# A change to a kernel

A Trainium2 kernel in raw Bass. Each change is traced through the code before it is run; then its result is given, and at the end why.

## The inputs

From the reference program:

~~~python
D_MODEL = 1024
BATCH = 1
SEQ = 1024
DEPTH = 1
HEAD_DIM = 64
ATTN_GROUPS = ((128, 1), (512, 4), (2048, 16))
HEADS_PER_GROUP = 4
N_ATTN_HEADS = HEADS_PER_GROUP * len(ATTN_GROUPS)
ATTN_WIDTH = N_ATTN_HEADS * HEAD_DIM
ATTN_OUT_WIDTH = HEADS_PER_GROUP * HEAD_DIM
LRU_WIDTH = D_MODEL
LRU_BLOCKS = 16
LRU_BLOCK_WIDTH = LRU_WIDTH // LRU_BLOCKS
LRU_C = 8.0
CONV_WIDTH = 4
N_EXPERTS = 16
CAPACITY_FACTOR = 2
EXPERT_FF = 2 * D_MODEL
ROPE_THETA = 10000.0
NORM_EPS = 1e-6
NEG_INF = -1e30
IN_WIDTH = 3 * ATTN_WIDTH + 2 * LRU_WIDTH + 2 * D_MODEL
IN_SPLITS = (ATTN_WIDTH, 2 * ATTN_WIDTH, 3 * ATTN_WIDTH, 3 * ATTN_WIDTH + LRU_WIDTH,
             3 * ATTN_WIDTH + 2 * LRU_WIDTH, 3 * ATTN_WIDTH + 2 * LRU_WIDTH + D_MODEL)
kernel_name = 'hybrid_dilated_attn_rglru_ec_moe_block'
~~~

The reference program's inputs, by name, type and shape:

~~~text
x: float32 [1, 1024, 1024]
c: float32 [1, 1024]
positions: int32 [1, 1024]
w_ada: float32 [1, 1024, 6144]
b_ada: float32 [1, 6144]
norm1_w: float32 [1, 1024]
w_in: float32 [1, 1024, 6400]
q_norm_w: float32 [1, 12, 64]
k_norm_w: float32 [1, 12, 64]
conv_w: float32 [1, 4, 1, 1024]
conv_b: float32 [1, 1024]
lru_w_a: float32 [1, 2, 16, 64, 64]
lru_b_a: float32 [1, 2, 1024]
lru_w_x: float32 [1, 2, 16, 64, 64]
lru_b_x: float32 [1, 2, 1024]
lru_lambda: float32 [1, 2, 1024]
w_attn_branch: float32 [1, 256, 1024]
w_lru_branch: float32 [1, 1024, 1024]
w_out: float32 [1, 1024, 1024]
norm2_w: float32 [1, 1024]
w_router: float32 [1, 1024, 16]
w_gate: float32 [1, 16, 1024, 2048]
w_up: float32 [1, 16, 1024, 2048]
w_down: float32 [1, 16, 2048, 1024]
~~~

## The kernel

This version passes the check below. Parts that the changes do not touch are left out, as marked.

~~~python
from contextlib import ExitStack
import numpy as np
import concourse.bass as bass
from concourse import mybir
P = 128
F32 = mybir.dt.float32
F32R = mybir.dt.float32r
I32 = mybir.dt.int32
U32 = mybir.dt.uint32
ALU = mybir.AluOpType
ACT = mybir.ActivationFunctionType
AX = mybir.AxisListType
D = 1024
T = 1024
KC = D // P
TT = T // P
HALF = 512
HD = 64
GROUPS = 3
ROWS = 32
SLOTS = 4
AW = GROUPS * SLOTS * HD
QK_CHUNKS = AW // P
# ... lines 24 to 28 left out
UNIT = 256
# ... lines 30 to 37 left out
V0_TILES = TT + 1
CONV = 4
# ... lines 40 to 57 stand in the diff
B_END = 88
def constants():
    c = np.zeros((P, C_END), np.float32)
# ... lines 61 to 66 stand in the diff
    far = NEG
    y = np.arange(WINDOW)
    c[:, C_M0:C_M1] = np.where(np.abs(y[None] - HD - p[:, None]) <= 64, 0.0, far)
# ... lines 70 to 75 left out
    c[:, C_TO0:C_TO12] = meet
# ... lines 77 to 95 stand in the diff
        plan += [("ga", n, "dve"), ("gl", n, "dve"), ("attn", n, "pe")]
    plan += [("out", n, "dve") for n in range(4)]
    return plan
class Build:
    def __init__(self, nc, ctx, dram):
        self.nc, self.ctx, self.dram = nc, ctx, dram
        self.plan = fetch_plan()
# ... lines 103 to 121 left out
        self.ada_read = self.sem("ada_read")
        self.raw_pe = self.sem("raw_pe")
        self.hi_ready = self.sem("hi_ready")
        self.split_ready = self.sem("split_ready")
        self.pair_done = self.sem("pair_done")
# ... lines 127 to 131 left out
        self.hi = self.sb("hi_ring", [P, 2, D], F32R, ctx)
        self.lo = self.sb("lo_ring", [P, 2, D], F32R, ctx)
    def sb(self, name, shape, dt=F32, ctx=None):
        return (ctx or self.ctx).enter_context(self.nc.sbuf_tensor(name, shape, dt))
    def ps(self, name, shape, ctx):
        return ctx.enter_context(self.nc.psum_tensor(name, shape, F32))
    def sem(self, name):
        return self.ctx.enter_context(self.nc.semaphore(name))
    def source(self, kind, n):
        d = self.dram
        w_in = d["w_in"][0].rearrange("(c p) n -> p c n", p=P)
# ... lines 143 to 149 stand in the diff
            return [w_in[:, :, start + n * P:start + (n + 1) * P] for start in (IN_XR, IN_YR)]
        if kind == "vv":
            return w_in[:, 4 * n:4 * n + 4, IN_V + UNIT:IN_V + 3 * UNIT]
# ... lines 153 to 160 left out
    def unit(self, kind, n):
        s = self.order[(kind, n)] % RAW
        if kind == "out":
            return self.raw[:, s, :].rearrange("p (c n) -> p c n", c=2)
        if kind in ("lru", "vv"):
            return self.raw[:, s, :].rearrange("p (c n) -> p c n", c=4)
        c = 2 if kind == "attn" else KC
        return self.raw[:, s, 0:c * UNIT].rearrange("p (c n) -> p c n", c=c)
    def fetch_until(self, sp, kind, n):
        self.fetch_count(sp, min(self.order[(kind, n)] + RAW + 1, len(self.plan)))
# ... lines 171 to 190 left out
    def arrived(self, eng, kind, n):
        u = self.order[(kind, n)]
        fetches = sum(2 if k == "xy" else 1 for k, _, _ in self.plan[u % RAW:u + 1:RAW])
        eng.wait_ge(self.raw_in[u % RAW], 16 * fetches)
    def item(self, kind, n, i):
        raw = self.unit(kind, n)
        if kind == "xy":
            s = self.order[(kind, n)] % RAW
            return self.raw[:, s, i * D:(i + 1) * D].rearrange("p (c n) -> p c n", c=KC)
        if kind == "v":
            return raw[:, 4 * i:4 * i + 4, :]
        if kind in ("lru", "vv"):
            return raw[:, 2 * i:2 * i + 2, :]
        if kind == "out":
            return raw[:, i, :]
        return raw[:, :, i * P:(i + 1) * P]
    def shaped(self, ring, kind, slot):
        if kind == "v":
            return ring[:, slot, :].rearrange("p (c n) -> p c n", c=4)
        if kind in ("lru", "vv"):
            return ring[:, slot, :].rearrange("p (c n) -> p c n", c=2)
        if kind == "out":
            return ring[:, slot, :]
        return ring[:, slot, :].rearrange("p (c n) -> p c n", c=KC)
    def split_high(self, act, kind, n, i):
        k = self.items[(kind, n)] + i
        if (kind, n) == ("vv", 2):
            n = 0
        self.arrived(act, kind, n)
        if k >= 2:
            act.wait_ge(self.pair_done, k - 1)
        self.nc.scalar.activation(self.shaped(self.hi, kind, k % 2), self.item(kind, n, i),
                                  ACT.Copy).then_inc(self.hi_ready, 1)
    def split_low(self, dve, kind, n, i):
        k = self.items[(kind, n)] + i
        if (kind, n) == ("vv", 2):
            n = 0
        dve.wait_ge(self.hi_ready, k + 1)
        self.nc.vector.tensor_tensor(self.shaped(self.lo, kind, k % 2), self.item(kind, n, i),
                                     self.shaped(self.hi, kind, k % 2).bitcast(F32),
                                     ALU.subtract).then_inc(self.split_ready, 1)
    def project(self, out2, kind, n, i, moving_hi, moving_lo, halves=(0, 1)):
        k = self.items[(kind, n)] + i
        self.nc.tensor.wait_ge(self.split_ready, k + 1)
        whi, wlo = (self.shaped(r, kind, k % 2) for r in (self.hi, self.lo))
        for half in halves:
# ... lines 237 to 242 left out
        if 1 in halves:
            last.then_inc(self.pair_done, 1)
        return last
class Chain:
    def __init__(self, eng, sem):
        self.eng, self.sem, self.n = eng, sem, 0
    def __call__(self, instruction):
        instruction.then_inc(self.sem, 1)
        self.n += 1
        self.eng.wait_ge(self.sem, self.n)
def out_high(b, act, g, n):
    b.arrived(act, "out", n)
    b.nc.scalar.activation(g.h_hi[:, 2 * n:2 * n + 2, :], b.unit("out", n), ACT.Copy).then_inc(b.out_hi, 1)
def out_low(b, dve, g, n):
# ... lines 257 to 262 stand in the diff
        dve.wait_ge(acc_free, u - 1)
    w = b.unit("ada", u)
    a = acc[:, u % 2, :]
# ... lines 266 to 271 left out
    ins.then_inc(b.ada_read, 1)
# ... lines 273 to 426 stand in the diff
    n_spread = 2 * n_qk
    vv_steps = [(r, m, t) for r in range(2) for m in ((0, 1, 2, 3) if r == 0 else (2, 3, 4, 5)) for t in range(4)]
    vv_last = (3, 5)
    with ExitStack() as ctx:
        pos_in, folded, trig = b.sem("pos_in"), b.sem("folded"), b.sem("trig")
        sq_ready, sum_done, swap_in = b.sem("sq_ready"), b.sem("head_sums"), b.sem("swap_in")
        rot_read, rotated = b.sem("rot_read"), b.sem("qk_rotated")
# ... lines 434 to 439 stand in the diff
        head_rows = b.sb("head_rows", [2 * ROWS, n_heads, HD], F32R, ctx)
        spare = g.v[:, 0:6 * T].rearrange("p (s n) -> p s n", n=T)
# ... lines 442 to 453 stand in the diff
        vv_item = lambda m: b.items[("vv", m // 2)] + m % 2
        vv_chunk = lambda m: 2 * (m % 4)
        item = lambda j: b.items[("qk", j // 2)] + j % 2
        place = g.qk
        stored = lambda j: place(j) if j % QK_CHUNKS < 2 else place(j).rearrange("p (c u a) -> p a u c", c=4, u=2)
        natural = lambda j, ap: ap if j % QK_CHUNKS < 2 else ap.rearrange("p (a u c) -> p a u c", u=2, c=4)
        halves = [slice(0, HALF), slice(HALF, T)]
# ... lines 461 to 476 stand in the diff
            nc.scalar.activation(cos[:, :], cos[:, :], ACT.Sin, scale=-1.0,
                                 bias=const[:, C_PI2:C_PI2 + 1]).then_inc(trig, 1)
            for j in range(n_qk):
                act.wait_ge(b.pair_done, item(j) + 1)
# ... lines 481 to 485 left out
                nc.scalar.activation(square[:, :], proj_out(j), ACT.Square).then_inc(sq_ready, 1)
                nc.scalar.activation(raw_qk[:, j % 2, :], proj_out(j), ACT.Identity,
                                     scale=par_a[:, w:w + 1]).then_inc(sq_ready, 1)
# ... lines 489 to 504 left out
            for t in range(V0_TILES):
                act.wait_ge(v_ps, t + 1)
                nc.scalar.activation(g.v0[:, t, :], ps_a[:, t % 4, 0:UNIT], ACT.Copy).then_inc(v_read, 1)
                if t == lag - 4:
                    act.wait_ge(inverted, 1)
                    nc.scalar.activation(r_split[0:ROWS, :], rstd[:, :], ACT.Copy).then_inc(rstd_hi, 1)
# ... lines 511 to 514 left out
            for t in range(4):
                act.wait_ge(v_ps, V0_TILES + t + 1)
                nc.scalar.activation(g.v12[:, t, :], ps_a[:, t, :], ACT.Copy).then_inc(v_read, 1)
            for i in range(2):
                b.split_high(act, "vv", 2, i)
# ... lines 520 to 547 stand in the diff
                nc.vector.tensor_tensor(rot[:, :], swapped[:, :], sin[:, :], ALU.mult).then_inc(rot_read, 1)
                chain(nc.vector.tensor_tensor(raw, raw, cos[:, :], ALU.mult))
# ... lines 550 to 561 stand in the diff
            nc.vector.reciprocal(rstd[:, :], rstd[:, :]).then_inc(inverted, 1)
            dve.wait_ge(rstd_hi, 3)
            nc.vector.tensor_tensor(r_split[ROWS:2 * ROWS, :], rstd[:, :], r_split[0:ROWS, :].bitcast(F32), ALU.subtract).then_inc(rstd_lo, 1)
            dve.wait_ge(rotated, n_qk)
            def normalise(m):
                j, h = divmod(m, 2)
                dve.wait_ge(spread_ps, m + 1)
                qk, by = place(j)[:, halves[h]], spread[m % 3]
                if j % QK_CHUNKS >= 2:
                    qk = place(j).rearrange("p (c u a) -> p c u a", c=4, u=2)[:, :, :, HD * h:HD * h + HD]
                    by = by.rearrange("p (a u c) -> p c u a", u=2, c=4)
                nc.vector.tensor_tensor(qk, qk, by, ALU.mult).then_inc(normalised, 1)
# ... lines 574 to 587 left out
            dve.wait_ge(g.acc_free, 24)
            chain(nc.vector.tensor_tensor(mod[:, 16:48], ps_mod[:, 16:48], par_a[:, A_BADA + 16:A_BADA + 48],
                                          ALU.add))
            nc.vector.scalar_tensor_tensor(out=mod[:, 32:40], in0=mod[:, 32:40], scalar=1.0,
                                           in1=par_a[:, A_N2:A_N2 + 8], op0=ALU.add,
                                           op1=ALU.mult).then_inc(mod_ready, 1)
        @block.tensor
        def _(pe):
            def head_sums(j):
                pe.wait_ge(sq_ready, 2 * j + 1)
                at = C_SEL + ROWS - 2 - 2 * j
                for h in range(2):
# ... lines 600 to 610 stand in the diff
            def spread_one(m):
# ... lines 612 to 617 left out
                nc.tensor.matmul(spread[m % 3], two, r_split[:, halves[h]], start=True, stop=True).then_inc(spread_ps, 1)
            k = b.items[("v", 0)]
            pe.wait_ge(b.split_ready, k + 2)
            for t in range(V0_TILES):
                if t >= 4:
                    pe.wait_ge(v_read, t - 3)
                for c in range(KC):
                    tok = lambda h: h[:, c, min(max(t * P - HD, 0), T - P):][:, 0:P]
# ... lines 626 to 636 left out
            for k, (r, m, t) in enumerate(vv_steps):
                if t == 0:
                    pe.wait_ge(b.split_ready, vv_item(m) + 1)
                first, final = m == (0, 2)[r], m == vv_last[r]
# ... lines 641 to 643 left out
                for c in range(2):
                    chunk = vv_chunk(m) + c
                    def tok(h):
# ... lines 647 to 655 stand in the diff
                        pe.wait_ge(v_ps, V0_TILES + 4 * r + 4)
                        pe.sem_inc(b.pair_done, 1)
                elif t == 3 and (r, m) not in ((0, 2), (0, 3)):
                    last.then_inc(b.pair_done, 1)
# ... lines 660 to 663 left out
def stage_attention(b, g):
# ... lines 665 to 668 left out
    with ExitStack() as ctx:
# ... lines 670 to 672 left out
        pv_done, o_read, link = b.sem("pv_done"), b.sem("o_read"), b.sem("attn_link")
# ... lines 674 to 684 left out
        ps_s, ps_e = g.ps_proj[:, 0:3, :], g.ps_proj[:, 3, :]
        ps_x, ps_y = (g.ps_proj[:, n:n + 2, :].rearrange("p a n -> p (a n)") for n in (0, 2))
        ps_t = b.ps("ps_t", [P, 2, HALF], ctx)
        ps_o = b.ps("ps_o", [P, 2, HALF], ctx)
        const = g.const
# ... lines 690 to 696 stand in the diff
            first, end = max(0, P * m - HD), min(T, P * m + P + HD)
            at = first - (P * m - HD)
# ... lines 699 to 703 left out
        def _(pe):
            def scores(k):
                h, m = steps[k]
                tile, keys1 = slice(m * P, (m + 1) * P), slice(m // 2 * WINDOW, (m // 2 + 1) * WINDOW)
                at, end, first, last_key = window(m)
# ... lines 709 to 721 left out
            def transpose(u):
                h, m = steps[u // 2]
                pe.wait_ge(p_ready, u + 1)
                if u:
                    pe.wait_ge(t_read_act, u)
                    pe.wait_ge(t_read_dve, u)
                for n, (at, _, _) in enumerate(blocks0(m)):
                    nc.tensor.transpose(ps_t[:, 0, n * P:(n + 1) * P], prob[:, u % SCORED, at:at + P], ident)
                for n in range(2, 5):
                    last = nc.tensor.transpose(flat_t[:, n * P:(n + 1) * P], prob[:, u % SCORED, n * P:(n + 1) * P], ident)
                last.then_inc(t_ps, 1)
# ... lines 733 to 948 left out
    for tap, dst, src in ((0, y[:, 2:T], x[:, 0:T - 2]), (1, y[:, 1:T], x[:, 0:T - 1]), (3, y[:, 0:T - 1], x[:, 1:T])):
# ... lines 950 to 959 left out
        sem = {n: b.sem("lru_" + n) for n in names}
# ... lines 961 to 969 left out
        ps_x, ps_y = g.ps_proj[:, 0:2, :], g.ps_proj[:, 2:4, :]
# ... lines 971 to 974 left out
        item = lambda j, i: b.items[("xy", j)] + i
        F, B = 0, 1
        block = ctx.enter_context(nc.Block())
        @block.sync
        def _(sp):
            b.fetch_until(sp, "xy", KC - 1)
        @block.gpsimd
        def _(pool):
            nc.gpsimd.memset(wg[:, :, :], 0.0).then_inc(sem["zeroed"], 1)
            pool.wait_ge(sem["zeroed"], 1)
            for j in range(KC):
                if j:
                    pool.wait_ge(sem["wg_lo"], j)
                for w, name in enumerate(("lru_w_a", "lru_w_x")):
                    for h in range(2):
                        dst = wg[HD * h:HD * (h + 1), w::2, HD * h:HD * (h + 1)]
                        src = d[name][0, :, 2 * j + h].rearrange("w k n -> k w n")
                        pool.dma_start(dst, src).then_inc(sem["gate_in"], 16)
# ... lines 993 to 1159 left out
        ps_a = lambda i: ps_b[:, 2 * i:2 * i + 2, :]
# ... lines 1161 to 1164 left out
        item = lambda n, q: b.items[(kinds[q][0], n)] + kinds[q][1]
# ... lines 1166 to 1169 left out
        block = ctx.enter_context(nc.Block())
# ... lines 1171 to 1184 left out
        def _(sp):
            b.fetch_count(sp, len(b.plan))
# ... lines 1187 to 1293 left out
        sem = {n: b.sem("out_" + n) for n in names}
        link = b.sem("out_link")
        w_hi, w_lo = g.h_hi, g.h_lo
        tile_hi, tile_lo = split_rings(g)
        spare = g.lru_t
        rows = lambda r: spare[:, r, :] if r < 2 else g.attn_t[:, 0, :]
# ... lines 1300 to 1307 left out
        const, mod = g.const, g.mod
# ... lines 1309 to 1318 left out
        x_dram = d["x"][0]
        block = ctx.enter_context(nc.Block())
# ... lines 1321 to 1372 left out
                                     bias=const[:, C_EPS:C_EPS + 1]).then_inc(sem["std"], 1)
# ... lines 1374 to 1391 left out
        def _(pool):
            for n in range(EARLY_SPLIT):
                for i in range(2):
                    pool.wait_ge(g.hi_ready, 2 * n + i + 1)
                    nc.gpsimd.tensor_tensor(half(tile_lo[:, n, :], i), half(raw_tile(g, n), i),
                                            half(tile_hi[:, n, :], i).bitcast(F32),
                                            ALU.subtract).then_inc(g.lo_ready, 1)
# ... lines 1399 to 1421 left out
                dve.wait_ge(sem["std"], t + 1)
# ... lines 1423 to 1515 left out
TILES = [("gate", 0), ("up", 0), ("gate", 1), ("up", 1), ("gate", 2), ("up", 2), ("down", 0),
         ("gate", 3), ("up", 3), ("down", 1), ("down", 2), ("down", 3)]
NT = len(TILES)
QUARTER = FF // 4
# ... lines 1520 to 1533 left out
def fetch_tile(d, g, sp, e, t, lo_ready=None, split=None):
# ... lines 1535 to 1540 left out
    dst = raw_tile(g, t).rearrange("p (c n) -> p c n", n=D if kind == "down" else QUARTER)
# ... lines 1542 to 1555 left out
        h_hi, h_lo = b.sb("moe_h_hi", [P, 4, 4, P], F32R, ctx), b.sb("moe_h_lo", [P, 4, 4, P], F32R, ctx)
# ... lines 1557 to 1561 left out
        silu_ready, hidden_ready = b.sem("moe_silu_ready"), b.sem("moe_hidden_ready")
# ... lines 1563 to 1566 left out
        block = ctx.enter_context(nc.Block())
# ... lines 1568 to 1572 left out
        at = {name: t for t, name in enumerate(TILES)}
# ... lines 1574 to 1580 left out
        def _(sp):
            sp.wait_ge(gathered, 16)
            for t in range(EARLY_TILES, FETCHED_AHEAD):
                fetch_tile(d, g, sp, 0, t, lo_ready, t - RAW_TILES + 1)
            def expert(e, last=False):
                for t in range(FETCHED_AHEAD, NT if last else NT + FETCHED_AHEAD):
                    split = e * NT + t - RAW_TILES + 1
                    fetch_tile(d, g, sp, e if t < NT else e + 1, t % NT, lo_ready, split)
            with sp.Fori(0, E - 1) as e:
                expert(e)
            expert(E - 1, last=True)
# ... lines 1592 to 1623 left out
            def low(e, t):
                for i in range(2):
                    dve.wait_ge(hi_ready, e * (2 * NT) + 2 * t + i + 1)
                    nc.vector.tensor_tensor(half(w_lo(t), i), half(raw_tile(g, t), i),
                                            half(w_hi(t), i).bitcast(F32), ALU.subtract).then_inc(lo_ready, 1)
# ... lines 1629 to 1737 left out
def program(nc, dram, out, debug=None):
    with ExitStack() as ctx:
        b = Build(nc, ctx, dram)
        g = Shared()
        g.const = b.sb("const", [P, C_END])
        g.par_a, g.par_b = b.sb("par_a", [P, A_END]), b.sb("par_b", [P, B_END])
        g.mod, g.cact, g.acc = b.sb("mod", [P, 48]), b.sb("silu_c", [P, KC]), b.sb("acc", [P, 2, UNIT])
        g.acc_free = b.sem("acc_free")
# ... lines 1746 to 1750 left out
        g.area = flat_tiles[:, ring_end:]
        g.h_hi, g.h_lo = b.sb("h_hi", [P, KC, T], F32R), b.sb("h_lo", [P, KC, T], F32R)
        g.hi_ready, g.lo_ready = b.sem("moe_hi_ready"), b.sem("moe_lo_ready")
# ... lines 1754 to 1768 stand in the diff
                stage_attention(b, g)
            g.lru_t = b.sb("lru_t", [P, KC, T], ctx=mixer)
# ... lines 1771 to 1784 left out
    arrays, dram = {}, {}
# ... lines 1786 to 1788 left out
        dram[name] = nc.dram_tensor(f"in_{name}", a.shape, mybir.dt.from_np(a.dtype), kind="ExternalInput").ap()
# ... lines 1790 to 1793 left out
~~~

## The check

Each version is built for the chip and then run in the instruction-level simulator with its race detector on. The run must end, and the outputs must be finite and agree with the reference within bounds. A version can fail by a data race, a semaphore race, a deadlock, NaN or inf, wrong values, a read of memory that it has not written, or a refusal by the build. The simulator fills memory that was never written with NaN and refuses most reads of bytes that still belong to an earlier tile.

## Change 1, to the kernel above

~~~diff
--- before.py
+++ after.py
@@ -40,18 +40,19 @@
 C_ID = 0
 C_ONE = C_ID + P
 C_EPS = C_ONE + 1
-C_SEL = C_EPS + 1
-C_SIGN = C_SEL + 2 * ROWS - 2
-C_M0 = C_SIGN + 1
+C_FOUR = C_EPS + 1
+C_FREQ = C_FOUR + 1
+C_PI2 = C_FREQ + 1
+C_SIGN = C_PI2 + 1
+C_SEL = C_SIGN + 1
+C_M0 = C_SEL + 2 * ROWS - 2
 C_M1 = C_M0 + WINDOW
 C_M2 = C_M1 + 2 * 2 * P
 C_TO0 = C_M2 + P
 C_TO12 = C_TO0 + P
 C_ROW12 = C_TO12 + P
 C_ROW0 = C_ROW12 + TT
-C_FREQ = C_ROW0 + TT
-C_PI2 = C_FREQ + 1
-C_END = C_PI2 + 1
+C_END = C_ROW0 + TT
 A_C, A_N1, A_N2, A_QN, A_KN, A_BADA = 0, 8, 16, 24, 30, 36
 A_END = A_BADA + 48
 B_CW, B_CB, B_BA, B_BX, B_LAM = 0, 32, 40, 56, 72
@@ -61,6 +62,7 @@
     p = np.arange(P)
     c[:, C_ID:C_ID + P] = np.eye(P)
     c[:, C_ONE] = 1.0
+    c[:, C_FOUR] = p % 32 == 0
     c[:, C_SEL + ROWS - 2:C_SEL + ROWS] = (p[:, None] // HD == np.arange(2)[None, :]) / HD
     half = HD // 2
     c[:, C_SIGN] = np.where(p % HD < half, -1.0, 1.0)
@@ -77,19 +79,18 @@
     c[:, C_TO12:C_ROW12] = meet.T
     c[:, C_ROW12:C_ROW0] = p[:, None] // 16 == np.arange(TT)[None]
     tile = np.arange(TT)[None]
-    c[:, C_ROW0:C_FREQ] = (p[:, None] % 4 == tile // 2) & (p[:, None] // 4 % 2 == tile % 2)
+    c[:, C_ROW0:C_END] = (p[:, None] % 4 == tile // 2) & (p[:, None] // 4 % 2 == tile % 2)
     inv = np.float32(10000.0) ** (-np.arange(half, dtype=np.float32) / np.float32(half))
     c[:, C_FREQ] = inv[p % half]
     c[:, C_EPS] = EPS
     c[:, C_PI2] = np.pi / 2
     return c
 def fetch_plan():
-    plan = [("ada", u, "dve") for u in range(8)]
     ada = lambda u: ("ada", u, "dve")
-    plan += [("qk", 0, "dve"), ada(8)]
+    plan = [("qk", 0, "dve")] + [ada(u) for u in range(8)]
     for n in range(1, 6):
-        plan += [("qk", n, "dve"), ada(7 + 2 * n), ada(8 + 2 * n)]
-    plan += [("v", 0, "dve"), ada(19), ada(20), ada(21), ("vv", 0, "dve"), ("vv", 1, "dve"), ada(22), ada(23)]
+        plan += [("qk", n, "dve"), ada(6 + 2 * n), ada(7 + 2 * n)]
+    plan += [("v", 0, "dve"), ada(18), ada(19), ada(20), ada(21), ("vv", 0, "dve"), ("vv", 1, "dve"), ada(22), ada(23)]
     plan += [("xy", n, "dve") for n in range(KC)]
     plan += [("ga", 0, "dve")] + [("lru", n, "dve") for n in range(8)] + [("gl", 0, "dve"), ("attn", 0, "pe")]
     for n in range(1, 4):
@@ -143,7 +144,7 @@
         rows = lambda w: w.rearrange("(c p) n -> p c n", p=P)
         cols = lambda w, start: w[:, :, start:start + UNIT]
         if kind == "ada":
-            return cols(rows(d["w_ada"][0]), n * UNIT)
+            return cols(rows(d["w_ada"][0]), ada_columns(n) * UNIT)
         if kind == "qk":
             return cols(w_in, (IN_Q if n < 3 else IN_K) + (n % 3) * UNIT)
         if kind == "xy":
@@ -257,6 +258,8 @@
     dve.wait_ge(b.out_hi, n + 1)
     b.nc.vector.tensor_tensor(g.h_lo[:, 2 * n:2 * n + 2, :], b.unit("out", n),
                               g.h_hi[:, 2 * n:2 * n + 2, :].bitcast(F32), ALU.subtract).then_inc(b.out_read, 1)
+def ada_columns(u):
+    return u // 2 + 4 * (u % 2) if u < 8 else u
 def ada_unit(b, dve, chain, u, acc, acc_free, cact):
     b.arrived(dve, "ada", u)
     if u >= 2:
@@ -273,154 +276,11 @@
 def ada_sum(b, pe, u, acc, acc_free, ps_mod, ones_col):
     pe.wait_ge(b.ada_read, u + 1)
     for i in range(2):
-        last = b.nc.tensor.matmul(ps_mod[:, 2 * u + i:2 * u + i + 1], acc[:, u % 2, i * P:(i + 1) * P],
+        at = 2 * ada_columns(u) + i
+        last = b.nc.tensor.matmul(ps_mod[:, at:at + 1], acc[:, u % 2, i * P:(i + 1) * P],
                                   ones_col, start=True, stop=True)
     last.then_inc(acc_free, 1)
-def stage_norm(b, g):
-    nc, d = b.nc, b.dram
-    with ExitStack() as ctx:
-        x_in = [b.sem(f"x_in{i}") for i in range(2)]
-        rows_in, const_in, rest_in = b.sem("rows_in"), b.sem("const_in"), b.sem("const_rest_in")
-        c_in, c_ps, rstd_ready = b.sem("c_in"), b.sem("c_ps"), b.sem("rstd_ready")
-        par_ps, par_ready, silu_ready = b.sem("par_ps"), b.sem("par_ready"), b.sem("silu_ready")
-        squares, std_ready, xn_ready = b.sem("squares"), b.sem("std_ready"), b.sem("xn_ready")
-        xt_ps, h_hi, h_lo = b.sem("xt_ps"), b.sem("h_hi"), b.sem("h_lo")
-        h32_dve, h32_act, mod_ready = b.sem("h32_dve"), b.sem("h32_act"), b.sem("mod1_ready")
-        link = b.sem("norm_link")
-        rows_a = b.sb("rows_a", [A_END, P], ctx=ctx)
-        rows_b = b.sb("rows_b", [B_END, P], ctx=ctx)
-        x = g.area[:, 0:TT * D].rearrange("p (t n) -> p t n", n=D)
-        scratch = b.sb("square_scratch", [P, D], ctx=ctx)
-        ss = b.sb("sum_squares", [P, TT], ctx=ctx)
-        std = b.sb("std", [P, TT], ctx=ctx)
-        rstd = b.sb("rstd", [P, TT], ctx=ctx)
-        h32 = b.sb("h32", [P, 4, HALF], ctx=ctx)
-        ps_par = b.ps("ps_par", [P, HALF], ctx)
-        ps_mod = b.ps("ps_mod0", [P, HALF], ctx)
-        ps_x = b.ps("ps_x", [P, 4, HALF], ctx)
-        const, par_a, par_b, mod, cact, acc = g.const, g.par_a, g.par_b, g.mod, g.cact, g.acc
-        x_dram = d["x"][0].rearrange("(t p) n -> p t n", p=P)
-        block = ctx.enter_context(nc.Block())
-        @block.sync
-        def _(sp):
-            sp.dma_start(const[:, 0:C_SEL], d["const"][:, 0:C_SEL]).then_inc(const_in, 16)
-            b.fetch_count(sp, 2)
-            sp.dma_start(x[:, 0:4, :], x_dram[:, 0:4, :]).then_inc(x_in[0], 16)
-            b.fetch_count(sp, 5)
-            sp.dma_start(x[:, 4:8, :], x_dram[:, 4:8, :]).then_inc(x_in[1], 16)
-            b.fetch_count(sp, 7)
-            sp.dma_start(const[:, C_SEL:], d["const"][:, C_SEL:]).then_inc(rest_in, 16)
-            b.fetch_until(sp, "ada", 7)
-        @block.scalar
-        def _(act):
-            rows = lambda ap: ap.rearrange("(r p) -> r p", p=P)
-            parts = [(rows_a, A_N1, d["norm1_w"][0]), (rows_a, A_N2, d["norm2_w"][0]),
-                     (rows_a, A_QN, d["q_norm_w"][0].rearrange("h n -> (h n)")),
-                     (rows_a, A_KN, d["k_norm_w"][0].rearrange("h n -> (h n)")),
-                     (rows_a, A_BADA, d["b_ada"][0]),
-                     (rows_b, B_CW, d["conv_w"][0].rearrange("w o n -> (w o n)")), (rows_b, B_CB, d["conv_b"][0]),
-                     (rows_b, B_BA, d["lru_b_a"][0].rearrange("w n -> (w n)")),
-                     (rows_b, B_BX, d["lru_b_x"][0].rearrange("w n -> (w n)")),
-                     (rows_b, B_LAM, d["lru_lambda"][0].rearrange("w n -> (w n)"))]
-            act.dma_start(rows_a[A_C:A_C + KC, :], rows(d["c"][0])).then_inc(c_in, 16)
-            act.wait_ge(c_ps, 1)
-            nc.scalar.activation(cact[:, :], ps_par[:, 2 * P:2 * P + KC], ACT.Silu).then_inc(silu_ready, 1)
-            for tile, at, ap in parts:
-                n = ap.shape[0] // P
-                act.dma_start(tile[at:at + n, :], rows(ap)).then_inc(rows_in, 16)
-            for t in range(TT):
-                if t % 4 == 0:
-                    act.wait_ge(x_in[t // 4], 16)
-                if t:
-                    act.wait_ge(squares, t)
-                nc.scalar.activation(scratch[:, :], x[:, t, :], ACT.Square,
-                                     accum_out=ss[:, t:t + 1]).then_inc(squares, 1)
-            act.wait_ge(squares, TT)
-            nc.scalar.activation(std[:, :], ss[:, :], ACT.Sqrt, scale=1.0 / D,
-                                 bias=const[:, C_EPS:C_EPS + 1]).then_inc(std_ready, 1)
-            act.wait_ge(rstd_ready, 1)
-            for t in range(TT):
-                nc.scalar.activation(x[:, t, :], x[:, t, :], ACT.Identity, scale=rstd[:, t:t + 1]).then_inc(xn_ready, 1)
-            for i in range(2):
-                b.split_high(act, "qk", 0, i)
-            act.wait_ge(mod_ready, 1)
-            for j in range(0, 2 * KC, 2):
-                c = j // 2
-                act.wait_ge(xt_ps, j + 2)
-                if j >= 4:
-                    act.wait_ge(h_lo, j - 2)
-                nc.scalar.activation(h32[:, (j + 1) % 4, :], ps_x[:, (j + 1) % 4, :], ACT.Identity,
-                                     scale=mod[:, 8 + c:9 + c], bias=mod[:, c:c + 1]).then_inc(h32_act, 1)
-                act.wait_ge(h32_dve, c + 1)
-                nc.scalar.activation(g.h_hi[:, c, 0:HALF], h32[:, j % 4, :], ACT.Copy).then_inc(h_hi, 1)
-                act.wait_ge(h32_act, c + 1)
-                nc.scalar.activation(g.h_hi[:, c, HALF:T], h32[:, (j + 1) % 4, :], ACT.Copy).then_inc(h_hi, 1)
-        def low(dve, j):
-            c, cols = j // 2, slice(j % 2 * HALF, (j % 2 + 1) * HALF)
-            dve.wait_ge(h_hi, j + 1)
-            nc.vector.tensor_tensor(g.h_lo[:, c, cols], h32[:, j % 4, :], g.h_hi[:, c, cols].bitcast(F32),
-                                    ALU.subtract).then_inc(h_lo, 1)
-        @block.vector
-        def _(dve):
-            chain = Chain(dve, link)
-            dve.wait_ge(silu_ready, 1)
-            for u in range(8):
-                ada_unit(b, dve, chain, u, acc, g.acc_free, cact)
-                if u == 5:
-                    dve.wait_ge(std_ready, 1)
-                    nc.vector.reciprocal(rstd[:, :], std[:, :]).then_inc(rstd_ready, 1)
-            dve.wait_ge(par_ps, 1)
-            nc.vector.tensor_copy(par_a[:, :], ps_par[:, 0:A_END]).then_inc(par_ready, 1)
-            nc.vector.tensor_copy(par_b[:, :], ps_par[:, P:P + B_END]).then_inc(par_ready, 1)
-            for i in range(2):
-                b.split_low(dve, "qk", 0, i)
-            dve.wait_ge(rest_in, 16)
-            dve.wait_ge(par_ready, 2)
-            dve.wait_ge(g.acc_free, 8)
-            chain(nc.vector.tensor_tensor(mod[:, 0:16], ps_mod[:, 0:16], par_a[:, A_BADA:A_BADA + 16], ALU.add))
-            nc.vector.scalar_tensor_tensor(out=mod[:, 8:16], in0=mod[:, 8:16], scalar=1.0, in1=par_a[:, A_N1:A_N1 + 8],
-                                           op0=ALU.add, op1=ALU.mult).then_inc(mod_ready, 1)
-            dve.wait_ge(mod_ready, 1)
-            def modulate(c):
-                j = 2 * c
-                dve.wait_ge(xt_ps, j + 1)
-                if j >= 4:
-                    dve.wait_ge(h_lo, j - 3)
-                nc.vector.tensor_scalar(h32[:, j % 4, :], ps_x[:, j % 4, :], mod[:, 8 + c:9 + c],
-                                        mod[:, c:c + 1], ALU.mult, ALU.add).then_inc(h32_dve, 1)
-            modulate(0)
-            for c in range(KC):
-                if c + 1 < KC:
-                    modulate(c + 1)
-                dve.wait_ge(h32_dve, c + 1)
-                low(dve, 2 * c)
-                low(dve, 2 * c + 1)
-        @block.tensor
-        def _(pe):
-            pe.wait_ge(const_in, 16)
-            pe.wait_ge(c_in, 16)
-            nc.tensor.transpose(ps_par[:, 2 * P:2 * P + KC], rows_a[A_C:A_C + KC, :],
-                                const[0:KC, C_ID:C_ID + KC]).then_inc(c_ps, 1)
-            for u in range(6):
-                ada_sum(b, pe, u, acc, g.acc_free, ps_mod, const[:, C_ONE:C_ONE + 1])
-            pe.wait_ge(rows_in, 16 * 10)
-            pe.wait_ge(silu_ready, 1)
-            nc.tensor.transpose(ps_par[:, 0:A_END], rows_a[:, :], const[0:A_END, C_ID:C_ID + A_END])
-            nc.tensor.transpose(ps_par[:, P:P + B_END], rows_b[:, :],
-                                const[0:B_END, C_ID:C_ID + B_END]).then_inc(par_ps, 1)
-            for u in (6, 7):
-                ada_sum(b, pe, u, acc, g.acc_free, ps_mod, const[:, C_ONE:C_ONE + 1])
-            for j in range(2 * KC):
-                c, half = j // 2, j % 2
-                if j >= 4:
-                    pe.wait_ge(h32_act if half else h32_dve, c - 1)
-                for i in range(4):
-                    t = 4 * half + i
-                    pe.wait_ge(xn_ready, TT)
-                    last = nc.tensor.transpose(ps_x[:, j % 4, i * P:(i + 1) * P], x[:, t, c * P:(c + 1) * P],
-                                               const[:, C_ID:C_ID + P])
-                last.then_inc(xt_ps, 1)
-def stage_qkv(b, g):
+def stage_front(b, g):
     nc, d = b.nc, b.dram
     n_qk = 2 * QK_CHUNKS
     n_heads = 2 * n_qk
@@ -434,6 +294,19 @@
         std_ready, inverted, rstd_hi, rstd_lo = b.sem("qk_std"), b.sem("qk_rstd"), b.sem("rstd_hi"), b.sem("rstd_lo")
         spread_ps, normalised = b.sem("spread_ps"), b.sem("qk_normalised")
         v_ps, v_read, link, mod_ready = b.sem("v_ps"), b.sem("v_read"), b.sem("qkv_link"), b.sem("mod_ready")
+        x_in = [b.sem(f"x_in{i}") for i in range(4)]
+        rows_in, const_in, rest_in = b.sem("rows_in"), b.sem("const_in"), b.sem("const_rest_in")
+        c_in, c_ps, par_ps, par_ready = b.sem("c_in"), b.sem("c_ps"), b.sem("par_ps"), b.sem("par_ready")
+        silu_ready, squares, x_std, diag_ready = b.sem("silu_ready"), b.sem("squares"), b.sem("x_std"), b.sem("diag_ready")
+        xt_ps, xt_act, xt_dve = b.sem("xt_ps"), b.sem("xt_read_act"), b.sem("xt_read_dve")
+        ada_copied, mod1_ready = b.sem("ada_copied"), b.sem("mod1_ready")
+        h_hi, h_lo, pool_link = b.sem("h_hi"), b.sem("h_lo"), b.sem("pool_link")
+        x = g.area[:, 0:TT * D].rearrange("p (t n) -> p t n", n=D)
+        rows_a, rows_b = g.area[0:A_END, 8 * T:8 * T + P], g.area[0:B_END, 8 * T + P:8 * T + 2 * P]
+        diag = g.area[:, 8 * T + 2 * P:8 * T + 4 * P].rearrange("p (a n) -> p a n", a=2)
+        ss, std, rstd_x = (g.area[:, 8 * T + 4 * P + n * TT:8 * T + 4 * P + (n + 1) * TT] for n in range(3))
+        square_x = g.area[:, 9 * T:10 * T]
+        x_dram = d["x"][0].rearrange("(t p) n -> p t n", p=P)
         rot = b.sb("rotated", [P, T], ctx=ctx)
         rstd = rot[0:ROWS, :]
         r_split = b.sb("rstd_split", [2 * ROWS, T], F32R, ctx)
@@ -442,12 +315,15 @@
         cos, sin, square, turns, raw_qk = (spare[:, 0, :], spare[:, 1, :], spare[:, 2, :], spare[:, 3, :],
                                            spare[:, 4:6, :])
         angle, swapped = rot, turns
-        pos = g.attn_t[:, 0, :].bitcast(I32)
+        pos, less, whole = g.attn_t[:, 0, :].bitcast(I32), g.attn_t[:, 0, :], g.attn_t[:, 1, :]
+        xt_six, xt_two = spare[:, 0:6, :], g.k_rest[:, 0:2, :]
+        x_t = lambda c: xt_six[:, c, :] if c < 6 else xt_two[:, c - 6, :]
         ps_a = b.ps("ps_proj", [P, 4, HALF], ctx)
         ps_s = b.ps("ps_headsums", [P, 2, HALF], ctx)
         ps_r = b.ps("ps_spread", [P, HALF], ctx)
         ps_mod = b.ps("ps_mod1", [P, HALF], ctx)
-        const, par_a, mod, cact, acc = g.const, g.par_a, g.mod, g.cact, g.acc
+        const, par_a, par_b, mod, cact, acc = g.const, g.par_a, g.par_b, g.mod, g.cact, g.acc
+        ps_ada, ps_par = ps_s, ps_r
         proj_out = lambda j: ps_a[:, 2 * (j % 2):2 * (j % 2) + 2, :].rearrange("p a n -> p (a n)")
         spread = [ps_r[:, :], ps_s[:, 0, :], ps_s[:, 1, :]]
         lag = 6
@@ -461,16 +337,63 @@
         block = ctx.enter_context(nc.Block())
         @block.sync
         def _(sp):
-            sp.dma_start(pos[:, :], d["positions"].to_broadcast([P, T])).then_inc(pos_in, 16)
+            sp.dma_start(const[:, 0:C_M0], d["const"][:, 0:C_M0]).then_inc(const_in, 16)
+            for i in range(4):
+                sp.dma_start(x[:, 2 * i:2 * i + 2, :], x_dram[:, 2 * i:2 * i + 2, :]).then_inc(x_in[i], 16)
+                if i == 1:
+                    sp.dma_start(pos[:, :], d["positions"].to_broadcast([P, T])).then_inc(pos_in, 16)
+            b.fetch_count(sp, 3)
+            b.fetch_until(sp, "qk", 1)
+            sp.dma_start(const[:, C_M0:], d["const"][:, C_M0:]).then_inc(rest_in, 16)
             b.fetch_until(sp, "vv", 1)
             b.fetch_count(sp, b.order[("xy", 2)])
+            sp.wait_ge(rest_in, 16)
         @block.scalar
         def _(act):
+            rows = lambda ap: ap.rearrange("(r p) -> r p", p=P)
+            parts = [(rows_a, A_N1, d["norm1_w"][0]), (rows_a, A_N2, d["norm2_w"][0]),
+                     (rows_a, A_QN, d["q_norm_w"][0].rearrange("h n -> (h n)")),
+                     (rows_a, A_KN, d["k_norm_w"][0].rearrange("h n -> (h n)")),
+                     (rows_a, A_BADA, d["b_ada"][0]),
+                     (rows_b, B_CW, d["conv_w"][0].rearrange("w o n -> (w o n)")), (rows_b, B_CB, d["conv_b"][0]),
+                     (rows_b, B_BA, d["lru_b_a"][0].rearrange("w n -> (w n)")),
+                     (rows_b, B_BX, d["lru_b_x"][0].rearrange("w n -> (w n)")),
+                     (rows_b, B_LAM, d["lru_lambda"][0].rearrange("w n -> (w n)"))]
+            act.dma_start(rows_a[A_C:A_C + KC, :], rows(d["c"][0])).then_inc(c_in, 16)
+            for tile, at, ap in parts:
+                n = ap.shape[0] // P
+                act.dma_start(tile[at:at + n, :], rows(ap)).then_inc(rows_in, 16)
+            act.wait_ge(c_ps, 1)
+            nc.scalar.activation(cact[:, :], ps_par[:, 2 * P:2 * P + KC], ACT.Silu).then_inc(silu_ready, 1)
+            def x_turned(t):
+                act.wait_ge(xt_ps, t + 1)
+                nc.scalar.activation(xt_two[:, :, t * P:(t + 1) * P], ps_a[:, 2 * (t % 2) + 1, 2 * P:4 * P].rearrange(
+                    "p (c n) -> p c n", c=2), ACT.Copy).then_inc(xt_act, 1)
+            for t in range(TT):
+                act.wait_ge(x_in[t // 2], 16)
+                if t:
+                    act.wait_ge(squares, t)
+                nc.scalar.activation(square_x, x[:, t, :], ACT.Square, accum_out=ss[:, t:t + 1]).then_inc(squares, 1)
+                act.wait_ge(squares, t + 1)
+                nc.scalar.activation(std[:, t:t + 1], ss[:, t:t + 1], ACT.Sqrt, scale=1.0 / D,
+                                     bias=const[:, C_EPS:C_EPS + 1]).then_inc(x_std, 1)
+                if t:
+                    x_turned(t - 1)
+            x_turned(TT - 1)
+            for i in range(2):
+                b.split_high(act, "qk", 0, i)
             for at in (0, ROWS):
                 nc.scalar.activation(head_rows[at:at + ROWS, :, :],
                                      const[at:at + ROWS, C_ID + at:C_ID + at + n_heads].unsqueeze(2).to_broadcast(
                                          [ROWS, n_heads, HD]), ACT.Copy).then_inc(rstd_hi, 1)
+            act.wait_ge(xt_act, TT)
+            act.wait_ge(xt_dve, TT)
+            for c in range(KC):
+                act.wait_ge(mod1_ready, c // 2 + 1)
+                nc.scalar.activation(g.h_hi[:, c, :], x_t(c), ACT.Identity, scale=mod[:, 8 + c:9 + c],
+                                     bias=mod[:, c:c + 1]).then_inc(h_hi, 1)
             act.wait_ge(folded, 1)
+            act.wait_ge(h_lo, 2)
             nc.scalar.activation(sin[:, :], angle[:, :], ACT.Sin, scale=const[:, C_SIGN:C_SIGN + 1]).then_inc(trig, 1)
             nc.scalar.activation(cos[:, :], angle[:, :], ACT.Abs).then_inc(trig, 1)
             act.wait_ge(trig, 2)
@@ -520,28 +443,77 @@
             for t in range(4):
                 act.wait_ge(v_ps, V0_TILES + 4 + t + 1)
                 nc.scalar.activation(g.v12[:, 4 + t, :], ps_a[:, t, :], ACT.Copy).then_inc(v_read, 1)
-        @block.vector
-        def _(dve):
-            chain = Chain(dve, link)
+        @block.gpsimd
+        def _(pool):
             two_pi = 2 * np.pi
             c1 = 6.28125
             c2 = float(np.round((two_pi - c1) * 2 ** 21) / 2 ** 21)
             c3 = two_pi - c1 - c2
             magic = 1.5 * 2 ** 23
-            dve.wait_ge(pos_in, 16)
-            chain(nc.vector.tensor_copy(angle[:, :], pos[:, :]))
-            chain(nc.vector.tensor_scalar(angle[:, :], angle[:, :], const[:, C_FREQ:C_FREQ + 1], None, ALU.mult))
-            chain(nc.vector.tensor_scalar(turns[:, :], angle[:, :], 1 / two_pi, magic, ALU.mult, ALU.add))
-            chain(nc.vector.tensor_scalar(turns[:, :], turns[:, :], magic, None, ALU.subtract))
+            chain = Chain(pool, pool_link)
+            pool.wait_ge(const_in, 16)
+            pool.wait_ge(pos_in, 16)
+            chain(nc.gpsimd.tensor_copy(angle[:, :], pos[:, :]))
+            chain(nc.gpsimd.tensor_scalar(angle[:, :], angle[:, :], const[:, C_FREQ:C_FREQ + 1], None, ALU.mult))
+            chain(nc.gpsimd.tensor_scalar(whole[:, :], angle[:, :], 1 / two_pi, magic, ALU.mult, ALU.add))
+            chain(nc.gpsimd.tensor_scalar(whole[:, :], whole[:, :], magic, None, ALU.subtract))
             for part in (c1, c2, c3):
-                chain(nc.vector.scalar_tensor_tensor(out=angle[:, :], in0=turns[:, :], scalar=-part,
-                                                     in1=angle[:, :], op0=ALU.mult, op1=ALU.add))
+                chain(nc.gpsimd.tensor_scalar(less[:, :], whole[:, :], -part, None, ALU.mult))
+                chain(nc.gpsimd.tensor_tensor(angle[:, :], less[:, :], angle[:, :], ALU.add))
             bound = float(np.nextafter(np.float32(np.pi), np.float32(0)))
-            nc.vector.tensor_scalar(angle[:, :], angle[:, :], bound, -bound, ALU.min,
-                                    ALU.max).then_inc(folded, 1)
-            dve.wait_ge(trig, 3)
+            nc.gpsimd.tensor_scalar(angle[:, :], angle[:, :], bound, -bound, ALU.min, ALU.max).then_inc(folded, 1)
+        @block.vector
+        def _(dve):
+            chain = Chain(dve, link)
+            for t in range(TT):
+                dve.wait_ge(x_std, t + 1)
+                chain(nc.vector.reciprocal(rstd_x[:, t:t + 1], std[:, t:t + 1]))
+                if t >= 2:
+                    dve.wait_ge(xt_ps, t - 1)
+                nc.vector.tensor_scalar(diag[:, t % 2, :], const[:, C_ID:C_ID + P], rstd_x[:, t:t + 1], None,
+                                        ALU.mult).then_inc(diag_ready, 1)
+                for done in ([t - 1] if t else []) + ([t] if t == TT - 1 else []):
+                    dve.wait_ge(xt_ps, done + 1)
+                    banks = ps_a[:, 2 * (done % 2):2 * (done % 2) + 2, :].rearrange("p a n -> p (a n)")
+                    nc.vector.tensor_copy(xt_six[:, :, done * P:(done + 1) * P], banks[:, 0:6 * P].rearrange(
+                        "p (c n) -> p c n", c=6)).then_inc(xt_dve, 1)
+            dve.wait_ge(par_ps, 1)
+            nc.vector.tensor_copy(par_a[:, :], ps_par[:, 0:A_END]).then_inc(par_ready, 1)
+            nc.vector.tensor_copy(par_b[:, :], ps_par[:, P:P + B_END]).then_inc(par_ready, 1)
+            for i in range(2):
+                b.split_low(dve, "qk", 0, i)
+            def ada_copy(u):
+                dve.wait_ge(b.ada_read, u + 1)
+                if u >= 2:
+                    dve.wait_ge(g.acc_free, u - 1)
+                nc.vector.tensor_copy(acc[:, u % 2, :], ps_ada[:, u % 2, 0:UNIT]).then_inc(ada_copied, 1)
+            def modulation(m):
+                dve.wait_ge(g.acc_free, 2 * m + 2)
+                pair = lambda ap: ap.rearrange("p (a c) -> p a c", a=2)[:, :, 2 * m:2 * m + 2]
+                chain(nc.vector.tensor_tensor(pair(mod[:, 0:16]), pair(ps_mod[:, 0:16]), pair(par_a[:, A_BADA:A_BADA + 16]),
+                                              ALU.add))
+                at = 8 + 2 * m
+                nc.vector.scalar_tensor_tensor(out=mod[:, at:at + 2], in0=mod[:, at:at + 2], scalar=1.0,
+                                               in1=par_a[:, A_N1 + 2 * m:A_N1 + 2 * m + 2], op0=ALU.add,
+                                               op1=ALU.mult).then_inc(mod1_ready, 1)
+                dve.wait_ge(mod1_ready, m + 1)
+            def modulate(c):
+                dve.wait_ge(h_hi, c + 1)
+                chain(nc.vector.tensor_scalar(x_t(c), x_t(c), mod[:, 8 + c:9 + c], mod[:, c:c + 1], ALU.mult, ALU.add))
+                nc.vector.tensor_tensor(g.h_lo[:, c, :], x_t(c), g.h_hi[:, c, :].bitcast(F32), ALU.subtract).then_inc(h_lo, 1)
+            dve.wait_ge(par_ready, 2)
+            ada_copy(0)
+            ada_copy(1)
+            for m in range(4):
+                modulation(m)
+                for i in range(2):
+                    modulate(2 * m + i)
+                    if m < 3:
+                        ada_copy(2 * m + 2 + i)
             def rotate(j):
                 raw = raw_qk[:, j % 2, :]
+                if j == 0:
+                    dve.wait_ge(trig, 3)
                 if j:
                     dve.wait_ge(rotated, j)
                 dve.wait_ge(swap_in, 64 * (j + 1))
@@ -550,12 +522,16 @@
                 dve.wait_ge(rot_read, j + 1)
                 nc.vector.tensor_tensor(stored(j), natural(j, rot[:, :]), natural(j, raw), ALU.add).then_inc(rotated, 1)
             for j in range(n_qk):
+                if j == 0:
+                    b.split_low(dve, "qk", 1, 0)
                 if j >= 1:
                     rotate(j - 1)
+                if j == 0:
+                    dve.wait_ge(b.ada_read, 8)
                 ada_unit(b, dve, chain, 8 + j, acc, g.acc_free, cact)
-                if j + 2 < n_qk:
+                if 0 < j < n_qk - 2:
                     b.split_low(dve, "qk", (j + 2) // 2, j % 2)
-                else:
+                elif j:
                     b.split_low(dve, "v", 0, j % 2)
             rotate(n_qk - 1)
             dve.wait_ge(std_ready, 2)
@@ -600,11 +576,72 @@
                     last = nc.tensor.matmul(ps_s[ROWS * h:ROWS * (h + 1), h, :], const[:, at:at + ROWS], square[:, halves[h]],
                                             start=(j == 0), stop=(j == n_qk - 1))
                 last.then_inc(sum_done, 1)
-            b.project(proj_out(0), "qk", 0, 0, g.h_hi, g.h_lo)
+            pe.wait_ge(const_in, 16)
+            pe.wait_ge(c_in, 16)
+            nc.tensor.transpose(ps_par[:, 2 * P:2 * P + KC], rows_a[A_C:A_C + KC, :],
+                                const[0:KC, C_ID:C_ID + KC]).then_inc(c_ps, 1)
+            for t in range(TT):
+                pe.wait_ge(diag_ready, t + 1)
+                if t >= 2:
+                    pe.wait_ge(xt_dve, t - 1)
+                    pe.wait_ge(xt_act, t - 1)
+                for c in range(KC):
+                    last = nc.tensor.matmul(ps_a[:, 2 * (t % 2) + c // 4, c % 4 * P:(c % 4 + 1) * P],
+                                            x[:, t, c * P:(c + 1) * P], diag[:, t % 2, :], start=True, stop=True)
+                last.then_inc(xt_ps, 1)
+            pe.wait_ge(rows_in, 16 * 10)
+            pe.wait_ge(silu_ready, 1)
+            nc.tensor.transpose(ps_par[:, 0:A_END], rows_a, const[0:A_END, C_ID:C_ID + A_END])
+            nc.tensor.transpose(ps_par[:, P:P + B_END], rows_b, const[0:B_END, C_ID:C_ID + B_END]).then_inc(par_ps, 1)
+            def ada_rows(u):
+                b.arrived(pe, "ada", u)
+                if u >= 2:
+                    pe.wait_ge(ada_copied, u - 1)
+                w = b.unit("ada", u)
+                for c in range(KC):
+                    at = ROWS * (c % 4)
+                    last = nc.tensor.matmul(ps_ada[at:at + ROWS, u % 2, 0:UNIT], cact[:, c:c + 1].to_broadcast([P, ROWS]),
+                                            w[:, c, :], start=(c < 4), stop=(c >= 4))
+                last.then_inc(b.ada_read, 1)
+            def ada_add(u):
+                pe.wait_ge(ada_copied, u + 1)
+                if u >= 2:
+                    pe.wait_ge(mod1_ready, u // 2)
+                for i in range(2):
+                    at = 2 * ada_columns(u) + i
+                    last = nc.tensor.matmul(ps_mod[:, at:at + 1], acc[:, u % 2, i * P:(i + 1) * P], const[:, C_FOUR:C_FOUR + 1],
+                                            start=True, stop=True)
+                last.then_inc(g.acc_free, 1)
+            def first_two(c):
+                pe.wait_ge(h_lo, c + 1)
+                for i in range(2):
+                    k = item(i)
+                    pe.wait_ge(b.split_ready, k + 1)
+                    whi, wlo = (b.shaped(r, "qk", k % 2) for r in (b.hi, b.lo))
+                    for cols in halves:
+                        for m, (w, a) in enumerate(((whi, g.h_hi), (whi, g.h_lo), (wlo, g.h_hi))):
+                            last = nc.tensor.matmul(proj_out(i)[:, cols], w[:, c, :], a[:, c, cols],
+                                                    start=(c == 0 and m == 0), stop=(c == KC - 1 and m == 2))
+                    if c == KC - 1:
+                        last.then_inc(b.pair_done, 1)
+            pe.wait_ge(xt_act, TT)
+            pe.wait_ge(xt_dve, TT)
+            for u in range(2):
+                ada_rows(u)
+            for u in range(2):
+                ada_add(u)
+            for m in range(4):
+                if m < 3:
+                    ada_rows(2 * m + 2)
+                    ada_rows(2 * m + 3)
+                first_two(2 * m)
+                if m < 3:
+                    ada_add(2 * m + 2)
+                    ada_add(2 * m + 3)
+                first_two(2 * m + 1)
             for j in range(n_qk):
-                if j + 1 < n_qk:
-                    if j:
-                        pe.wait_ge(sq_ready, 2 * j)
+                if 1 < j + 1 < n_qk:
+                    pe.wait_ge(sq_ready, 2 * j)
                     b.project(proj_out(j + 1), "qk", (j + 1) // 2, (j + 1) % 2, g.h_hi, g.h_lo)
                 head_sums(j)
                 ada_sum(b, pe, 8 + j, acc, g.acc_free, ps_mod, const[:, C_ONE:C_ONE + 1])
@@ -647,9 +684,9 @@
                         by_class = h[:, chunk, :].rearrange("p (a u c) -> p c u a", u=2, c=4)
                         return by_class[:, tile // 2, tile % 2, :]
                     w = lambda ring: b.shaped(ring, "vv", vv_item(m) % 2)[:, c, :]
-                    for x, (a, y) in enumerate(((g.h_hi, b.hi), (g.h_lo, b.hi), (g.h_hi, b.lo))):
-                        last = nc.tensor.matmul(ps_a[:, t, :], tok(a), w(y), start=(first and c == 0 and x == 0),
-                                                stop=(final and c == 1 and x == 2))
+                    for z, (a, y) in enumerate(((g.h_hi, b.hi), (g.h_lo, b.hi), (g.h_hi, b.lo))):
+                        last = nc.tensor.matmul(ps_a[:, t, :], tok(a), w(y), start=(first and c == 0 and z == 0),
+                                                stop=(final and c == 1 and z == 2))
                 if final:
                     last.then_inc(v_ps, 1)
                     if t == 3 and r == 1:
@@ -690,7 +727,7 @@
         flat_t = ps_t[:, :, :].rearrange("p a n -> p (a n)")
         ident = const[:, C_ID:C_ID + P]
         to0, to12 = const[:, C_TO0:C_TO12], const[:, C_TO12:C_ROW12]
-        row12, row0 = const[:, C_ROW12:C_ROW0], const[:, C_ROW0:C_FREQ]
+        row12, row0 = const[:, C_ROW12:C_ROW0], const[:, C_ROW0:C_END]
         spread_bank = lambda h, n: (ps_t, ps_o)[n // 2][:, n % 2, :] if h else ps_e
         block = ctx.enter_context(nc.Block())
         def window(m):
@@ -1754,15 +1791,14 @@
         with ExitStack() as mixer:
             b.rings(mixer, flat_tiles[:, 0:ring_end])
             g.attn_t = b.sb("attn_t", [P, 2, T], ctx=mixer)
-            stage_norm(b, g)
             with ExitStack() as qkv:
                 in_area = (EARLY_TILES * TILE - ring_end) // T
-                k_rest = b.sb("k_rest", [P, 2 * QK_CHUNKS - in_area, T], ctx=qkv)
-                g.qk = lambda n: g.area[:, n * T:(n + 1) * T] if n < in_area else k_rest[:, n - in_area, :]
+                g.k_rest = b.sb("k_rest", [P, 2 * QK_CHUNKS - in_area, T], ctx=qkv)
+                g.qk = lambda n: g.area[:, n * T:(n + 1) * T] if n < in_area else g.k_rest[:, n - in_area, :]
                 g.v = b.sb("v", [P, (V0_TILES + 2 * TT) * UNIT], ctx=qkv)
                 g.v0 = g.v[:, 0:V0_TILES * UNIT].rearrange("p (t n) -> p t n", n=UNIT)
                 g.v12 = g.v[:, V0_TILES * UNIT:].rearrange("p (t n) -> p t n", n=2 * UNIT)
-                stage_qkv(b, g)
+                stage_front(b, g)
                 banks = ExitStack()
                 g.ps_proj = b.ps("ps_projected", [P, 4, HALF], banks)
                 g.conv_done = b.sem("lru_conv_done")
~~~

### Trace

1. The hunks in order.
- Constants: columns reordered, `C_FOUR` added, `C_END` now ends `C_ROW0`.
- `fetch_plan`: qk 0 first, then ada 0..7, with the later ada units renumbered.
- `source`, `ada_columns`, `ada_sum`: column permutation for u < 8.
- `stage_norm` is deleted and merged into `stage_front`. Its x, rows, diag and statistics go into `g.area`, and x transposed goes into `spare` 0..5 and `k_rest` 0..1.
- PSUM: `ps_ada` aliases `ps_s`, `ps_par` aliases `ps_r`, and `ps_mod` is shared.
- Act, Pool, DVE and PE get new preludes, and the first two qk items are projected chunk by chunk.
- vv renames `x` to `z`; attention's `row0` ends at `C_END`; `program` exposes `g.k_rest`.

2. Constants. The first DMA covers `0:C_M0`, which holds identity, ONE, EPS, FOUR, FREQ, PI2, SIGN and SEL. `C_SEL` is 62 wide; head sum 0 reads from C_SEL+30 for 32 columns, ending exactly at `C_M0`. Head sum 11 starts at C_SEL+8. The masks arrive in the second DMA, and SP ends with `sp.wait_ge(rest_in, 16)`. No printed line of this stage reads past `C_M0`. Pool and PE wait `const_in`. Act reaches its first const read only after `c_ps`, which PE gives after `const_in`; DVE follows `x_std`. Closed.

3. Plan. Ada units: 0..7 after qk 0; n=1 gives 8, 9; n=5 gives 16, 17; then 18..21, and 22, 23. All 24 appear once. DVE consumes 8+j for j=0..11, that is 8..19. Splits: j=0 takes qk (1,0) first; j=1 gives (1,1); j=9 gives (5,1); j=10 and 11 give v 0 and 1. None is lost or doubled. `fetch_count`'s body and RAW are left out; `arrived` is computed from the plan, so it follows the new order.

4. Does qk 0 in the first slot block ada? Its slot is free once DVE's two `split_low` run. They need only `split_high` after `x_turned(7)` and `par_ps`, and neither needs an ada unit. SP can then go on, and PE's `ada_rows` frees the ada slots. No cycle.

5. Transposes. `x[:, t, c]` stationary with `diag` moving gives channels × tokens, each token scaled by its rstd. PSUM pair 2*(t%2). At t=0 no wait; at t=2 PE waits `xt_dve` 1 and `xt_act` 1, so pair 0 has been read; at t=7 it waits for 6 of each, which covers pair 1's t=5. DVE rewrites the diag slot at t=2 after `xt_ps` 1. At t=7 DVE handles done=6 and then done=7, after publishing diag 8. Act's `x_turned(t-1)` follows x_std t+1. No cycle. Four products in one bank all have start=True: the Trainium skill's PSUM page says this clears bits and not data, and nothing accumulates here.

6. Do DVE and Act touch one bank together? DVE reads `banks[:, 0:6 * P]`, which is the whole first bank and columns 0..255 of the second. Act reads `2 * (t % 2) + 1, 2 * P:4 * P`, columns 256..511 of that second bank. Both follow the same `xt_ps` count and nothing orders them. The PSUM page states that ScalarE read against VectorE read in one bank and quadrant raises a collision on silicon, even at disjoint columns. The two reads share no bytes and neither writes, so a byte-overlap race test has nothing to report; whether the simulator flags read against read is not shown. This stays an open risk.

7. `g.area`. x takes 0..8T, the rows, diag and statistics sit in 8T..9T, and `square_x` is 9T..10T. `in_area`'s parts are left out; `xt_two` needs two chunks in `k_rest` and the area needs 10T. Later writers are `rotate`'s stores to place(j). They come after DVE has seen `xt_ps` 8, `x_std` 8 and `par_ps`, so all readers of x, rows, diag and square are done.

8. `spare` overlap. sin is spare 1 and cos spare 0, which were x_t(1) and x_t(0). Act waits `h_lo` 2, so DVE has finished both. square (2), turns (3) and raw_qk (4, 5) are written only after `pair_done`, which needs `h_lo` 8. Place(10) and (11) would overlay x_t(6), x_t(7) if in_area is 10; the rotations come later still. Closed by `act.wait_ge(h_lo, 2)` and `pe.wait_ge(h_lo, c + 1)`.

9. ada by PE. Chunks c=0..3 start partitions 0, 32, 64, 96; c=4..7 accumulate into the same quadrants. The zero region is bank × quadrant, so the four starts do not clear each other. Each quadrant holds 32 equal rows of a two-chunk sum, and `C_FOUR` has a one at rows 0, 32, 64, 96, so the total is right. The start partition 96 is a legal column tile by the skill's TensorE page. `ada_rows(2)` waits `ada_copied` 1, so bank 0 has been read.

10. Modulation. u=2m is column block m, u=2m+1 is block 4+m, so PSUM columns 2m, 2m+1 and 8+2m, 9+2m. `modulation(m)` waits `acc_free` 2m+2. PE's `ada_add(2)` waits `mod1_ready` 1, so no PE write meets DVE's read of `ps_mod`. Loop for m=0: DVE modulate(0), copy 2, modulate(1), copy 3; PE rows 2, rows 3 (after copied 2), first_two(0), add 2, add 3. At m=3 there are no more copies. Each wait has an earlier supplier.

11. `ada_read` has two incrementing engines: PE for 0..7 and DVE from 8. DVE waits `b.ada_read` 8 before `ada_unit(8)`, so the counts do not mix. `ada_unit(8)` waits `acc_free` 7 before acc slot 0, last read by add 6.

12. `first_two`: four banks, one group each, start at c=0 m=0 and stop at c=7 m=2. `pair_done` goes up for item 0, then item 1. The main loop skips item 1 by `1 < j + 1`; at j=1 it waits `sq_ready` 2, so item 0's banks are read before item 2. head_sums reuse `ps_s` after PE has waited `ada_copied` 8 in `ada_add(7)`.

13. Pool. `pos` and `less` share bytes; the copy to angle is chained before `less` is written. `whole` is written before it is read. All operands are SBUF, as Pool requires. Two rounded steps replace the fused op with no meaningful numeric change. `folded` gates Act.

14. Numbers: Act computes hi from scale and bias, and DVE recomputes the same value before subtracting, so hi+lo differs by rounding only. par_a is complete before Act's loop, since `par_ready` 2 precedes every h_lo.

15. Weighing: no missing order on overlapping bytes, no cycle, no unwritten read and no wrong column was found. The riskiest new access is sin and cos over x_t(1) and x_t(0), closed by `act.wait_ge(h_lo, 2)`. The residual doubt is step 6, the unordered reads of one bank by Act and DVE, then the unseen area size. Forecast: it passes, with a bank conflict as the main alternative.

Verdict before the run: it passes the check (chance of passing: 64 in 100).

### Result

The version failed with a data race.

~~~text
PsumBankConflict: PSUM bank conflict (core 0): Activation READ(ps_proj) and the earlier DVE READ(ps_proj) both use PSUM bank 1, partitions 0-31, and nothing orders them: the earlier instruction is DVE instruction #5 and engine Activation is only synchronized with DVE instructions through #2.
Prior Instruction I-488 : DVE TensorCopy wait:S[xt_ps]>=1 out=[dt.float32@v_set:[[6400, 128], [1024, 6], [1, 128]]] in=[dt.float32@ps_proj_set:[[2048, 128], [1, 768]]]  update:S[xt_read_dve]++1
Current Instruction I-154 : ACT Activation wait:S[xt_ps]>=1 out=[dt.float32@k_rest_set:[[2048, 128], [1024, 2], [1, 128]]] in=[dt.float32@ps_proj_set+768:[[2048, 128], [1, 256]], 0, 1, 0] func=ActivationFunctionType.Copy  update:S[xt_read_act]++1
~~~

## Trying a fix

Step 6 found it: at `xt_ps` 1, DVE instruction #5 reads columns 0..767 and Act reads from offset 768, both using `ps_proj` bank 1. Act is ordered only through DVE #2, the first `diag` write. `x_turned` must also wait for the matching `xt_dve` count.

~~~diff
--- before.py
+++ after.py
@@ -368,4 +368,5 @@
             def x_turned(t):
                 act.wait_ge(xt_ps, t + 1)
+                act.wait_ge(xt_dve, t + 1)
                 nc.scalar.activation(xt_two[:, :, t * P:(t + 1) * P], ps_a[:, 2 * (t % 2) + 1, 2 * P:4 * P].rearrange(
                     "p (c n) -> p c n", c=2), ACT.Copy).then_inc(xt_act, 1)
~~~

Act's read now follows DVE's copy of the same tile. The next DVE read of that pair follows `xt_ps`, before which PE waited for `xt_act`, so both directions are ordered. Act publishes `x_std` t+1 before `x_turned(t-1)`, and that is all DVE needs from Act for copy t-1, so no cycle forms; copy 7 needs no further Act step. The remaining risk is a later fault in the large merged stage, in ada slots or left-out lines. Chance of passing: 77 in 100.

The patched version passed the check.

The pass confirms that ordering the two readers clears the conflict; the patched version was not run on a chip. The patch cures the fault and gives up overlap of the two copies of a tile. "that is all DVE needs from Act" is too narrow: PE's `pe.wait_ge(xt_act, t - 1)` also needs Act's earlier copies. A wait on `xt_act` before DVE's copy would be another place to mend, untested.

## Why change 1 failed

The rule goes by bank and quadrant, not by bytes; the Trainium skill's PSUM page gives it and includes reads against reads. Before the change, DVE read `ps_x[:, j % 4, :]` and Act read `ps_x[:, (j + 1) % 4, :]`, whole and different banks. On a chip, reads that coincide raise a collision error and mostly return wrong data; no run shows how often these would coincide.

The trace in hindsight. Step 6 found the exact pair and the rule that settles it, and then put it aside. It argued that "The two reads share no bytes and neither writes, so a byte-overlap race test has nothing to report", which assumed a checker that compares bytes. Nothing in the check says that its race detector compares only bytes, and the PSUM page says to guard by bank and quadrant rather than by address. The finding was strong enough to forecast a failure, yet step 15 ranked it as a residual doubt beneath a pass.

Step 5's "pair 0 has been read" is true, but it covers PE against the readers, not the readers against each other. That PE wait for both engines is also why the patched version needs one new wait: the next product in the pair already follows both copies. Steps 8 and 9 hold.

To carry over. When a change lets two different engines access PSUM with nothing ordering them, map each access to its bank and quadrants. If they share a quadrant of one bank, an ordering between the two is needed, even for disjoint columns and even when both only read.
